# A change to a kernel

A Trainium2 kernel in raw Bass. Each change is traced through the code before it is run; then its result is given, and at the end why.

## The inputs

From the reference program:

~~~python
D_MODEL = 1024
BATCH = 1
SEQ = 256
DEPTH = 1
HEAD_DIM = 64
A_Q_HEADS = 8
A_KV_HEADS = 2
A_WINDOW = 128
B_GROUPS = ((128, 1), (512, 4), (2048, 16))
B_HEADS_PER_GROUP = 8
A_WIDTH = A_Q_HEADS * HEAD_DIM
B_WIDTH = B_HEADS_PER_GROUP * HEAD_DIM
N_BRANCHES = 2
N_BUCKETS = 32
MAX_DISTANCE = 1024
REL_HEADS = A_Q_HEADS + len(B_GROUPS) * B_HEADS_PER_GROUP
PROJ_SIZES = (A_WIDTH, A_KV_HEADS * HEAD_DIM, A_KV_HEADS * HEAD_DIM,
              len(B_GROUPS) * B_WIDTH, len(B_GROUPS) * B_WIDTH, len(B_GROUPS) * B_WIDTH,
              A_WIDTH, B_WIDTH, N_BRANCHES * D_MODEL)
IN_WIDTH = sum(PROJ_SIZES)
EPS = 1e-6
NEG_INF = -1e30
DEPTH_2 = 2
BRANCH_W = D_MODEL // 2
N_BRANCH = 3
NSA_HEADS = 8
NSA_GROUPS = 2
NSA_HPG = NSA_HEADS // NSA_GROUPS
NSA_DH = BRANCH_W // NSA_HEADS
NSA_KV = NSA_GROUPS * NSA_DH
CMP_BLOCK = 32
CMP_STRIDE = 16
CMP_HIDDEN = 2 * NSA_DH
SEL_BLOCK = 64
SEL_TOPK = 8
WINDOW = 512
Q_BLOCK = 128
RET_HEADS = 4
RET_DK = RET_DV // 2
def setup_inputs(seed=0):
    out = dict(first_inputs(seed))
    for name, value in second_inputs(seed + 1).items():
        if name != "x":
            out[name + "_2"] = value
    return out
def setup_inputs(seed=0):
    import zlib
    import numpy as np
    out = dict(_drawn_inputs(seed))
    spreads = {}
    factors = {'norm_gain': 8.0,
     'q_norm_a': 8.0,
     'k_norm_a': 8.0,
     'q_norm_b': 8.0,
     'k_norm_b': 8.0,
     'sink_a': 8.0,
     'b_merge': 8.0,
     'cmp_pe_k_2': 29.328,
     'ret_gn_2': 23.12,
     'conv_b_2': 162.706,
     'conv_ln_b_2': 51.696,
     'rel_table_2': 8.0,
     'norm_mix_2': 8.0,
     'cmp_w1_k_2': 8.0,
     'cmp_w2_k_2': 8.0,
     'cmp_pe_v_2': 8.0,
     'cmp_w1_v_2': 8.0,
     'cmp_w2_v_2': 8.0,
     'conv_w_2': 5.464,
     'conv_ln_g_2': 50.353,
     'norm_mlp_2': 8.0}
    for name, (base, spread) in spreads.items():
        noise = np.random.default_rng([zlib.crc32(name.encode()), seed]).standard_normal(out[name].shape)
        drawn = base * np.exp(spread * noise) if base else spread * noise
        out[name] = jnp.asarray(drawn.astype(out[name].dtype))
    for name, factor in factors.items():
        out[name] = (out[name] * factor).astype(out[name].dtype)
    return out
~~~

## The kernel

This version passes the check below. Parts that the changes do not touch are left out, as marked.

~~~python
from contextlib import ExitStack
import numpy as np
import concourse.bass as bass
from concourse import mybir
F32 = mybir.dt.float32
F32R = mybir.dt.float32r
ALU = mybir.AluOpType
ACT = mybir.ActivationFunctionType
AX = mybir.AxisListType
P = 128
TOKENS, D = 256, 1024
NB = TOKENS // P
KC = D // P
HD = 64
H = 8
# ... lines 16 to 20 left out
LAYERS = 2
GROUPS = ((128, 1), (512, 4), (2048, 16))
N_CMP, CMP_STRIDE, CMP_LEN = 15, 16, 32
TAPS = 31
RET_H = 4
FF_PANELS = 8
TOEP = 3 * P
RUN = 2 * P
A_ROW, B_ROW = 2 * 3 * RUN, 2 * 5 * RUN
ROW = A_ROW + B_ROW + 512
# ... lines 31 to 110 left out
BIAS_AT = {("qa", KC - 1): 0, **{("kava", k): k + 1 for k in range(KC)}}
# ... lines 112 to 125 left out
    def __init__(self, names, buffers, before=None):
        self.before = before or [0] * buffers
# ... lines 128 to 133 left out
        self.after = count
# ... lines 135 to 140 left out
    def turn(self, kind, name):
        t = self.turns[kind]
        b, before = t.at[name]
        return b, before if self.l is None else self.l * t.each[b] + before
# ... lines 145 to 183 left out
LOW_OF_BRANCH = (AREA_2["yc"], AREA_2["brT_lo"], within("L", 0, 1024))
# ... lines 185 to 190 left out
def block_kernel(nc, a, out):
    ctx = ExitStack()
    with ctx:
        def sb(name, *shape):
            return ctx.enter_context(nc.sbuf_tensor(name, [P, *shape], F32))
        def sem(name):
            return ctx.enter_context(nc.semaphore(name))
# ... lines 198 to 203 left out
        hT_hi = ctx.enter_context(nc.sbuf_tensor("hT_high", [P, KC, TOKENS], F32R))
        hT_lo = ctx.enter_context(nc.sbuf_tensor("hT_low", [P, KC, TOKENS], F32R))
# ... lines 206 to 218 left out
        heads_out = ctx.enter_context(nc.psum_tensor("heads_out", [P, NB, GROUP * HD], F32))
# ... lines 220 to 241 left out
        def pars(name):
            s, e = PAR_AT[name]
            return par[:, s:e]
# ... lines 245 to 281 left out
        half_used = sem("half_used")
# ... lines 283 to 302 left out
        gate_tanh = sem("gate_tanh_ready")
        merge_sum = sem("merge_bias_added")
        merge_tanh = sem("merge_tanh_ready")
        logits = sem("logits_ready")
        probs = sem("probs_ready")
        pv_done = sem("pv_done")
        group_done = sem("head_group_done")
        group_evicted = sem("head_group_evicted")
# ... lines 311 to 316 stand in the diff
        conv_rstd = sem("conv_rstd_ready")
        conv_normed = sem("conv_normed")
        conv_z = sem("conv_z_tanh_ready")
        blocks_ready = sem("blocks_ready")
        hid_in = sem("gelu_argument_ready")
        hid_tanh = sem("gelu_tanh_ready")
        hid_ready = sem("hidden_ready")
        cmp_logits = sem("compressed_logits_ready")
# ... lines 325 to 350 left out
        def wait_used(eng, part, name):
# ... lines 352 to 356 left out
            else:
                n = used_before(name, part.halves)
                eng.wait_ge(half_used, count(part, PER["half_used"][0], PER["half_used"][1], n + 1))
# ... lines 360 to 373 left out
        def round_half(act, part, n):
            if past_end(part, n):
                return
            name, slot, before, hi = places(part, n)
# ... lines 378 to 381 left out
            if part.l is None and n == 0:
                act.activation(ring_hi[:, hi, 0:w // 2], ring[:, slot, 0:w // 2], ACT.Copy).then_inc(first_high, 1)
                act.activation(ring_hi[:, hi, w // 2:w], ring[:, slot, w // 2:w], ACT.Copy).then_inc(high_ready, 1)
                return
            act.activation(ring_hi[:, hi, 0:w], ring[:, slot, 0:w], ACT.Copy).then_inc(high_ready, 1)
        def index_of(part, half):
            return [h for h, _ in part.halves].index(half)
        def round_after(act, part, *used):
            for half in used:
                round_half(act, part, index_of(part, half) + HI_SLOTS)
        def low_half(g, part, n):
            if past_end(part, n):
                return
            name, slot, _, hi = places(part, n)
# ... lines 396 to 405 left out
            g.tensor_tensor(ring_lo[:, slot, 0:w], ring[:, slot, 0:w], ring_hi[:, hi, 0:w], ALU.subtract).then_inc(low_ready, 1)
# ... lines 407 to 420 left out
        def tile_of(eng, part, name):
            return tile[wait_done(eng, tile_done, part, "tile", name)]
        def panel_of(eng, part, name):
            return panel[wait_done(eng, panel_done, part, "panel", name)]
        def tile_sem(part, name):
            return tile_evicted[part.turn("tile", name)[0]]
# ... lines 427 to 483 left out
        def _(sp):
# ... lines 485 to 546 left out
            sp.dma_start(two("gain"), a["gains"][0].partition_broadcast(P)).then_inc(gain_loaded, 16)
# ... lines 548 to 554 left out
            for l in range(LAYERS):
                part = layer(l)
                for i, (name, p) in enumerate(LAYER_HALVES):
                    if i >= SLOTS:
                        load_half(part, name, a["w_layers"][l * N_HALVES + i])
                    if name == "down0/6":
                        sp.wait_ge(squared, l * 8 + 8)
                        sp.dma_start(two("gain"), a["gains"][l + 1].partition_broadcast(P)).then_inc(gain_loaded, 16)
# ... lines 563 to 577 left out
            for s in range(SLOTS):
                sp.wait_ge(half_loaded[s], 16 * (HALVES_2.after[s] + (LAYERS - 1) * HALVES_2.each[s]))
        @block.tensor
        def _(pe):
# ... lines 582 to 586 left out
            def panel_for(part, name):
                b, before = part.turn("panel", name)
                if part.l is not None or before:
                    pe.wait_ge(panel_evicted[b], before * 2)
                return panel[b], panel_done[b]
# ... lines 592 to 599 left out
            def wait_parts(part, name):
                if name == "qa/0":
                    pe.wait_ge(first_low, 1)
                else:
                    pe.wait_ge(low_ready, count(part, len(FIRST_HALVES), N_HALVES, index_of(part, name) + 1))
                return ring_hi[:, part.turn("high", name)[0], :], ring_lo[:, part.turn("half", name)[0], :]
            def rows_out(part, name, of, halves, width=512, plan=None, step=None, ready=None, after={}):
                ps, done = panel_for(part, name)
                for i, half in enumerate(halves):
                    if ready:
                        ready(i)
                    hi, lo = (w[:, 0:4 * width].rearrange("p (k n) -> p k n", k=4) for w in wait_parts(part, half))
                    for k in range(4):
# ... lines 613 to 615 left out
                        for b in range(NB):
                            high, low = (t[:, 4 * i + k, b * P:(b + 1) * P] for t in of)
                            pe.matmul(ps[:, b, 0:width], high, hi[:, k, :], start=first, stop=False)
                            pe.matmul(ps[:, b, 0:width], high, lo[:, k, :], start=False, stop=False)
                            mm = pe.matmul(ps[:, b, 0:width], low, hi[:, k, :], start=False, stop=last)
                        if last:
                            mm.then_inc(done, 1)
                        elif k == 3:
                            mm.then_inc(half_used, 1)
# ... lines 625 to 627 left out
                        if 4 * i + k in after:
                            after[4 * i + k]()
            def columns_out(part, name):
                ps, done = panel_for(part, name)
                for i in range(2):
                    hi, lo = (w.rearrange("p (k n) -> p k n", k=KC) for w in wait_parts(part, f"{name}/{i}"))
                    for m in range(2):
                        cols, to = slice(m * P, (m + 1) * P), ps[:, i, m * TOKENS:(m + 1) * TOKENS]
                        for k in range(KC):
                            pe.matmul(to, hi[:, k, cols], hT_hi[:, k, :], start=(k == 0), stop=False)
# ... lines 638 to 643 stand in the diff
                    mm = pe.transpose(ps[0:rows, i * P:(i + 1) * P], source(i), ident[:, :])
                mm.then_inc(done, 1)
            def turn_columns(part, name, rows, i, ready, base):
                pe.wait_ge(ready, base + (i + 1))
                for b in range(NB):
                    turn(part, f"{name}{b}{i}", lambda c: rows[:, b, (4 * i + c) * P:(4 * i + c + 1) * P])
            def columns_ready(part, name, i):
                for b in range(NB):
                    wait_evicted(part, f"{name}{b}{i}")
            def project_merged(part, branch, of, last_chunk, base):
                rows_out(part, branch, of, [f"{branch}/0"], after={2: lambda: turn_columns(part, "m", tok, 0, merged, base)})
                rows_out(part, "wo0", of_h, two_halves("wo0"), ready=lambda i: columns_ready(part, "m", i),
                         after={1: lambda: turn_columns(part, "m", tok, 1, merged, base)})
                rows_out(part, "wo1", of_h, two_halves("wo1"), after=last_chunk)
            def turn_next(part, i, b):
                pe.wait_ge(h_ready, next_ready(part, i, b))
                turn(part, f"n{b}{i}", lambda c: tok[:, b, (4 * i + c) * P:(4 * i + c + 1) * P])
            def turn_next_at(part, i, at):
                return {at + b: lambda b=b: turn_next(part, i, b) for b in range(NB)}
            def operand_ready(part, name):
                for b in range(NB):
                    for i in range(2):
                        wait_evicted(part, f"{name}{b}{i}")
# ... lines 667 to 677 left out
            def head_bias_row(i):
# ... lines 679 to 682 left out
                ps, done = tile_for(part, f"bias{i}")
                pe.matmul(ps[0:H, :], tabs[:, t * H:(t + 1) * H], onehot[:, i, :], start=True, stop=True).then_inc(done, 1)
# ... lines 685 to 690 left out
            for n, p in enumerate(FIRST_PANELS[:11]):
                rows_out(part, p, of_h, two_halves(p), 256 if p == "kava" else 512,
                         ready=(lambda i: columns_ready(part, "x", i)) if p == "qa" else None,
                         after={k: lambda i=i: head_bias_row(i) for (q, k), i in BIAS_AT.items() if q == p})
# ... lines 695 to 704 left out
            def scores_first(kind, h, g):
                ps, done = tile_for(part, f"S{kind}{h}{g}")
                for b in range(NB):
                    bs = slice(b * P, (b + 1) * P)
                    if kind == "A":
                        r, c = head_rows(h)
                        mm = pe.matmul(ps[:, b * TOKENS:(b + 1) * TOKENS], qaT[r, c, bs], kaT[r, :], start=True, stop=True)
                        continue
                    r, c = slice(HD * (h % 2), HD * (h % 2) + HD), h // 2
                    if g == 0:
                        mm = pe.matmul(ps[:, b * TOKENS:(b + 1) * TOKENS], qbT[r, 0, c, bs], kbT[r, 0, c, :], start=True, stop=True)
                        continue
                    for j, group in enumerate((2, 1)):
                        s = b * TOKENS + j * P
                        mm = pe.matmul(ps[:, s:s + P], qbT[r, group, c, bs], kbT[r, group, c, bs], start=True, stop=True)
                mm.then_inc(done, 1)
# ... lines 721 to 729 left out
            def step_first(e, u):
                kind, h, n = units[u]
                L = one("L").rearrange("p (s b j) -> p s b j", s=2, b=2)[:, u % 2]
                PT = one("PT").rearrange("p (s g j) -> p s g j", s=2, g=2)[:, u % 2]
# ... lines 734 to 747 left out
                else:
# ... lines 749 to 767 left out
                    mm.then_inc(group_done if u % GROUP == GROUP - 1 else pv_done, 1)
# ... lines 769 to 777 left out
            for l in range(LAYERS):
# ... lines 779 to 795 left out
                PR = two("PR").rearrange("p (h n) -> p h n", h=RET_H)
# ... lines 797 to 800 left out
                def compress(i):
# ... lines 802 to 812 left out
                    mm.then_inc(done, 1)
                def compress_2():
# ... lines 815 to 820 left out
                    mm.then_inc(done, 1)
                def compressed_scores():
                    for g in range(2):
                        ps, done = tile_after(part, f"cmpS{g}", ["cmp2"] if g == 0 else [])
                        for b in range(NB):
                            for i in range(4):
                                r, c = head_rows(4 * g + i)
                                s = (b * 4 + i) * N_CMP
                                mm = pe.matmul(ps[:, s:s + N_CMP], qT[r, c, b * P:(b + 1) * P],
                                               two("kcmpT")[r, g * N_CMP:(g + 1) * N_CMP], start=True, stop=True)
                        mm.then_inc(done, 1)
                def compressed_out():
                    ps, done = panel_for(part, "Oc")
                    wait_evicted(part, "PcT")
                    vblk = two("vblk").rearrange("p (g n) -> p g n", g=2)
                    for b in range(NB):
                        for g in range(2):
                            mm = pe.matmul(ps[:, b, g * 4 * HD:(g + 1) * 4 * HD], PcT[:, 2 * b + g, :], vblk[:, g, :],
                                           start=True, stop=True)
                    mm.then_inc(done, 1)
                def ret_scores(h):
                    ps, done = tile_after(part, f"R{h}", transposed("rot") if h == 0 else [])
                    r = slice(HD * (h % 2), HD * (h % 2) + HD)
                    pe.matmul(ps[:, 0:TOKENS], rT[r, 2 + h // 2, 0:P], rT[r, h // 2, :], start=True, stop=True)
                    pe.matmul(ps[:, TOKENS:TOKENS + P], rT[r, 2 + h // 2, P:TOKENS], rT[r, h // 2, P:TOKENS],
                              start=True, stop=True).then_inc(done, 1)
                def retention_out():
                    vr = two("vr").rearrange("p (b n) -> p b n", b=2)
                    ps, done = panel_for(part, "Or")
                    bv, before = part.turn("panel", "vr")
                    pe.wait_ge(panel_evicted[bv], before * 2 + 2)
                    for h in range(RET_H):
# ... lines 853 to 856 left out
                        mm = pe.matmul(ps[:, 1, hv], PR[:, h, TOKENS:TOKENS + P], vr[:, 1, hv], start=False, stop=True)
                    mm.then_inc(done, 1)
                def step_layer(e, u):
# ... lines 860 to 863 left out
                    PT = two("PT").rearrange("p (s j) -> p s j", s=2)[:, u % 2]
                    if e == "S":
# ... lines 866 to 869 left out
                        ps, done = tile_for(part, f"S{kind}{h}0")
                        pe.matmul(ps[:, 0:P], qT[r, c, 0:P], kT[r, w, 0:P], start=True, stop=True)
                        pe.matmul(ps[:, P:3 * P], qT[r, c, P:TOKENS], kT[r, w, :], start=True, stop=True).then_inc(done, 1)
# ... lines 873 to 875 left out
                    elif e == "V":
# ... lines 877 to 885 left out
                        mm = pe.matmul(heads_out[:, 1, hd], PT[:, 2 * P:3 * P], vsw[:, 1, s:s + HD], start=False, stop=True)
                        mm.then_inc(group_done if u % GROUP == GROUP - 1 else pv_done, 1)
# ... lines 888 to 912 left out
                    elif e == "cz":
                        for b in range(NB):
                            pe.wait_ge(conv_normed, l * 2 + (b + 1))
                            turn(part, f"cz{b}", lambda c: staged[:, b, 1, c * P:(c + 1) * P])
                    elif e == "y":
                        for b in range(NB):
                            pe.wait_ge(y_ready, l * 2 + (4 + 2))
                            turn(part, f"y{b}", lambda c: two("y").rearrange("p (b n) -> p b n", b=2)[:, b, c * P:(c + 1) * P])
# ... lines 921 to 927 left out
                for name in transposed("oR") + transposed("y"):
                    last[part.turn("tile", name)[0]] = name
                for name in last.values():
                    wait_evicted(part, name)
                for i in range(3):
                    if i == 2:
                        pe.wait_ge(branch_ready, l + 1)
                    for c in range(1 if i == 2 else 2):
# ... lines 936 to 944 stand in the diff
                             ready=lambda i: pe.wait_ge(squared, l * 8 + (i + 1)),
                             after=turn_next_at(part, 0, 8) if c == 1 and l < LAYERS - 1 else {})
        @block.scalar
        def _(act):
            def row_squares(b, n):
                return act.activation(tok[:, b, :], x[:, b, :], ACT.Square, accum_out=ss[:, b:b + 1]).then_inc(squares, 1)
            def evict_next(part, i, b):
                ps = tile_of(act, part, f"n{b}{i}")
                act.activation(hT_hi[:, 4 * i:4 * i + 4, b * P:(b + 1) * P], ps[:, :].rearrange("p (c t) -> p c t", c=4),
# ... lines 954 to 965 left out
            def evict_x(i, b):
                ps = tile_of(act, part, f"x{b}{i}")
# ... lines 968 to 986 left out
            def evict_bias_row(t):
                ps = tile_of(act, part, f"bias{t}")
                if t == 8:
                    to, of = rows[:, A_ROW + B_ROW:ROW], ps[0:H, :]
                else:
                    to = rows_a[:, t] if t < 3 else rows_b[:, t - 3]
                    of = ps[0:H, :].rearrange("p (s j) -> p s j", s=2)
                act.activation(to, of, ACT.Copy).then_inc(tile_sem(part, f"bias{t}"), 1)
# ... lines 995 to 1002 left out
            def evict_heads(n):
                p = NORMED[n]
                col = 8 + gain[p]
                for b in range(NB):
# ... lines 1007 to 1009 left out
                    if p == "kava":
                        to, w = one("kaT")[:, b * P:(b + 1) * P], P
                        src = ps[:, 0:P]
                    else:
# ... lines 1014 to 1016 left out
                        to = area[:, base:base + 1024].rearrange("p (c t) -> p c t", c=4)[:, :, b * P:(b + 1) * P]
                        src = ps[:, :].rearrange("p (c t) -> p c t", c=4)
                    act.activation(to, src, ACT.Identity, scale=first[:, col:col + 1])\
                       .then_inc(tile_sem(part, f"{p}{b}"), 1)
# ... lines 1021 to 1037 left out
            def step_first(e, u):
# ... lines 1039 to 1043 left out
                elif e == "T":
                    PT = one("PT").rearrange("p (s g j) -> p s g j", s=2, g=2)[:, u % 2]
                    if u >= 2:
                        wait_products(act, part, u - 2)
                    for g in range(n):
                        ps = tile_of(act, part, f"T{kind}{h}{g}")
                        act.activation(PT[:, g, :], ps[:, :], ACT.Copy).then_inc(tile_sem(part, f"T{kind}{h}{g}"), 1)
                elif e == "V" and u + 1 < len(units):
                    exp_first(u + 1)
            for n, p in enumerate(FIRST_PANELS[:17]):
# ... lines 1054 to 1065 left out
                if n < len(NORMED):
                    for b in range(NB):
# ... lines 1068 to 1070 left out
                        act.activation(squares_of[:, b, 0:w], ps[:, b, 0:w], ACT.Square, scale=rstd[:, b:b + 1]).then_inc(head_sq, 1)
# ... lines 1072 to 1095 left out
            def evict_merged(part, i):
                for b in range(NB):
                    ps = tile_of(act, part, f"m{b}{i}")
                    if part.l is None:
                        to, of = sorted_columns(hT_hi, i, b), ps[:, :].rearrange("p (c i s) -> p c i s", c=4, s=2)
                    else:
                        to, of = hT_hi[:, 4 * i:4 * i + 4, b * P:(b + 1) * P], ps[:, :].rearrange("p (c t) -> p c t", c=4)
                    act.activation(to, of, ACT.Copy, scale=0.5).then_inc(merged_high, 1)
# ... lines 1104 to 1112 left out
            for l in range(LAYERS):
# ... lines 1114 to 1118 left out
                for b in range(NB):
                    act.activation(tz[:, b, :], ps[:, b, :], ACT.Tanh, scale=rstd_half[:, b:b + 1]).then_inc(gr_tanh, 1)
                round_after(act, part, "gr/1", "cb/0")
                act.wait_ge(conv_gate_in, l + 1)
                act.activation(two("tz"), two("tz"), ACT.Tanh, scale=0.5).then_inc(conv_gate, 1)
# ... lines 1124 to 1127 left out
                for b in range(NB):
                    act.activation(vsw[:, b, :], ps[:, b, 0:256], ACT.Identity, scale=rstd[:, b:b + 1])
                    act.activation(gt[:, b, :], ps[:, b, 256:280], ACT.Tanh, scale=rstd_half[:, b:b + 1]).then_inc(panel_sem(part, "vsg"), 1)
# ... lines 1131 to 1141 left out
                def step_layer(e, u):
# ... lines 1143 to 1145 left out
                    elif e == "T":
                        PT = two("PT").rearrange("p (s j) -> p s j", s=2)[:, u % 2]
# ... lines 1148 to 1150 left out
                        act.activation(PT, ps[:, 0:3 * P], ACT.Copy).then_inc(tile_sem(part, f"T{kind}{h}0"), 1)
                    elif e == "V" and u + 1 < len(units):
                        exp_layer(u + 1)
                    elif e == "cmpHv":
                        act.wait_ge(hid_in, l + 1)
                        act.activation(two("ht"), two("hy"), ACT.Tanh, scale=GELU_C).then_inc(hid_tanh, 1)
                    elif e == "rot":
                        for b in range(NB):
                            ps = tile_of(act, part, f"rot{b}")
                            act.activation(rT[:, :, b * P:(b + 1) * P], ps[:, :].rearrange("p (c t) -> p c t", c=4), ACT.Copy)\
                               .then_inc(tile_sem(part, f"rot{b}"), 1)
                    elif e == "cmp2":
# ... lines 1163 to 1169 left out
                        c.then_inc(tile_sem(part, "cmp2"), 1)
# ... lines 1171 to 1174 left out
                    elif e == "PcT":
                        ps = tile_of(act, part, "PcT")
                        act.activation(two("PcT"), ps[:, :], ACT.Copy).then_inc(tile_sem(part, "PcT"), 1)
                    elif e == "y":
                        for b in range(NB):
                            ps = tile_of(act, part, f"y{b}")
                            act.activation(branch_parts(0)[0][:, :, b * P:(b + 1) * P], ps[:, :].rearrange("p (c t) -> p c t", c=4),
                                           ACT.Copy, scale=0.5).then_inc(y_high, 1)
                    elif e == "cz":
                        for b in range(NB):
                            ps = tile_of(act, part, f"cz{b}")
                            for c in range(4):
                                i = act.activation(z[:, c, b * P:(b + 1) * P], ps[:, c * P:(c + 1) * P], ACT.Identity,
                                                   scale=lnh[:, 0, c:c + 1], bias=lnh[:, 1, c:c + 1])
                            i.then_inc(tile_sem(part, f"cz{b}"), 1)
                        act.drain()
                        act.activation(two("tz"), two("z"), ACT.Tanh).then_inc(conv_z, 1)
                for p in LAYER_WIDE:
                    for s in range(KC):
                        if s == 4:
                            round_after(act, part, *(["vr/0", "w1v"] if p == "vr" else [f"{p}/0"]))
                        for e, u in LAYER_PLAN[p, s]:
                            step_layer(e, u)
                    if p == "qkr":
                        round_after(act, part, "qkr/1", "w1k")
                        continue
                    ps = panel_of(act, part, p)
                    for b in range(NB):
                        if p == "vr":
                            act.activation(two("vr").rearrange("p (b n) -> p b n", b=2)[:, b, :], ps[:, b, :], ACT.Identity,
                                           scale=rstd[:, b:b + 1]).then_inc(panel_sem(part, p), 1)
                        else:
                            i = int(p[2])
                            act.activation(mgt[:, i, b, :], ps[:, b, :], ACT.Tanh, scale=rstd_half[:, b:b + 1])\
                               .then_inc(panel_sem(part, p), 1)
                    round_after(act, part, f"{p}/1")
                round_after(act, part, "br00/0", "br01/0", "br10/0", "br11/0", "br20/0")
# ... lines 1212 to 1218 stand in the diff
                sq = two("sq").rearrange("p (s n) -> p s n", s=2)
                for i in range(FF_PANELS):
                    round_after(act, part, f"ff{i}/0")
                    act.wait_ge(squares_full, l * 8 + (i + 1))
                    act.activation(hidden_parts()[0][:, 4 * i:4 * i + 4, :], sq[:, i % 2, :].rearrange("p (k t) -> p k t", k=4),
                                   ACT.Copy).then_inc(squares_high, 1)
                    round_after(act, part, f"ff{i}/1")
                round_after(act, part, *[f"down0/{i}" for i in range(FF_PANELS)], "down1/0", "down1/1")
# ... lines 1227 to 1229 left out
                round_after(act, part, *[f"down1/{i}" for i in range(2, FF_PANELS - 1)])
                if l < LAYERS - 1:
                    finish_next(part)
                round_after(act, part, f"down1/{FF_PANELS - 1}")
            act.wait_ge(x_updated, X_UPDATES)
# ... lines 1235 to 1237 left out
        def _(v):
# ... lines 1239 to 1248 left out
            def lows_to(part, half):
                until = index_of(part, half) + HI_SLOTS + 1
                for n in range(lows[0], until):
                    low_half(v, part, n)
                lows[0] = until
            def operand_parts(part, tiles, b, i, gain):
                ps = tile_of(v, part, f"{tiles}{b}{i}")
                bs = slice(b * P, (b + 1) * P)
                v.tensor_tensor(hT_hi[:, 4 * i:4 * i + 4, bs], ps[:, :].rearrange("p (c t) -> p c t", c=4),
                                gain[:, 4 * i:4 * i + 4].unsqueeze(2).broadcast_to([P, 4, P]), ALU.mult)
                v.drain()
                for c in range(4):
                    k = 4 * i + c
                    e = v.scalar_tensor_tensor(hT_lo[:, k, bs], ps[:, c * P:(c + 1) * P], gain[:, k:k + 1],
                                               hT_hi[:, k, bs], ALU.mult, ALU.subtract)
                e.then_inc(tile_sem(part, f"{tiles}{b}{i}"), 1)
            def outputs_low(part, name, to, scale, base):
                for b in range(NB):
                    ps = tile_of(v, part, f"{name}{b}")
                    v.wait_ge(y_high, base + (b + 1))
                    bs = slice(b * P, (b + 1) * P)
                    v.scalar_tensor_tensor(to[1][:, :, bs], ps[:, :].rearrange("p (c t) -> p c t", c=4), scale,
                                           to[0][:, :, bs], ALU.mult, ALU.subtract).then_inc(tile_sem(part, f"{name}{b}"), 1)
            def low_tile(part, name, i, b, scale):
                ps = tile_of(v, part, f"{name}{b}{i}")
                ks, bs = slice(4 * i, 4 * i + 4), slice(b * P, (b + 1) * P)
                if part.l is None:
                    lo, of, hi = sorted_columns(hT_lo, i, b), ps[:, :].rearrange("p (c i s) -> p c i s", c=4, s=2), sorted_columns(hT_hi, i, b)
                else:
                    lo, of, hi = hT_lo[:, ks, bs], ps[:, :].rearrange("p (c t) -> p c t", c=4), hT_hi[:, ks, bs]
                v.scalar_tensor_tensor(lo, of, scale, hi, ALU.mult, ALU.subtract).then_inc(tile_sem(part, f"{name}{b}{i}"), 1)
# ... lines 1280 to 1283 left out
            def first_low_tile(i, b):
                v.wait_ge(x_high, 2 * i + b + 1)
                ps = tile_of(v, part, f"x{b}{i}")
                bs = slice(b * P, (b + 1) * P)
# ... lines 1288 to 1291 left out
                e.then_inc(tile_sem(part, f"x{b}{i}"), 1)
# ... lines 1293 to 1305 left out
            def logits_first(u):
# ... lines 1307 to 1315 left out
                for g in range(n):
# ... lines 1317 to 1325 left out
                    e.then_inc(tile_sem(part, f"S{kind}{h}{g}"), 1)
# ... lines 1327 to 1343 left out
            for n, p in enumerate(FIRST_PANELS[:17]):
# ... lines 1345 to 1376 left out
                elif p in ("ga", "gb"):
# ... lines 1378 to 1380 left out
                    to = one("sga" if p == "ga" else "sgb").rearrange("p (b n) -> p b n", b=2)
# ... lines 1382 to 1402 left out
            def merge(part, branches, mgt, base):
                for i in range(branches):
                    for c in range(2):
                        ps = panel_of(v, part, f"br{i}{c}")
                        cs = slice(c * 512, (c + 1) * 512)
                        if i or c:
                            lows_to(part, f"br{i if c else i - 1}{1 - c}/0")
# ... lines 1410 to 1414 left out
                            else:
                                v.scalar_tensor_tensor(g, g, 1.0, ps[:, b, :], ALU.add, ALU.mult)\
                                 .then_inc(panel_sem(part, f"br{i}{c}"), 1)
                        if i:
                            v.drain()
                            for b in range(NB):
                                g = mgt[:, 2 * i + c, b, :]
                                e = v.tensor_tensor(tok[:, b, cs], tok[:, b, cs], g, ALU.add)
                            if i == branches - 1:
# ... lines 1424 to 1430 stand in the diff
                    if scale is None:
                        v.tensor_tensor(x[:, b, cs], x[:, b, cs], ps[:, b, :], ALU.add).then_inc(panel_sem(part, name), 1)
                    else:
                        v.scalar_tensor_tensor(x[:, b, cs], ps[:, b, :], scale[:, b:b + 1], x[:, b, cs], ALU.mult, ALU.add)\
                         .then_inc(panel_sem(part, name), 1)
# ... lines 1436 to 1441 stand in the diff
                v.tensor_tensor(tok[:, b, cs], x[:, b, cs], two("gain")[:, cs], ALU.mult).then_inc(h_ready, 1)
            def next_low(part, c):
                bd = 1 if part.l is None else part.l + 2
                for b in range(NB):
                    v.wait_ge(x_high, 4 * bd + 2 * c + b + 1)
                    ps = tile_of(v, part, f"n{b}{c}")
                    ks, bs = slice(4 * c, 4 * c + 4), slice(b * P, (b + 1) * P)
                    v.tensor_tensor(hT_lo[:, ks, bs], ps[:, :].rearrange("p (c t) -> p c t", c=4), hT_hi[:, ks, bs],
                                    ALU.subtract).then_inc(tile_sem(part, f"n{b}{c}"), 1)
            def next_columns(part, name, c, scale=None):
                add_columns(part, name, c, scale, split=c == 1)
# ... lines 1453 to 1456 left out
            lows_to(part, "mg3/1")
# ... lines 1458 to 1460 left out
            lows_to(part, "wo0/0")
            v.wait_ge(x_again, 16)
            next_columns(part, "wo0", 0)
# ... lines 1464 to 1477 left out
            for l in range(LAYERS):
# ... lines 1479 to 1496 left out
                R = two("R")
                v.tensor_copy(R, tile_of(v, part, "rs")[:, 0:TOKENS]).then_inc(tile_sem(part, "rs"), 1)
# ... lines 1499 to 1553 left out
                for i in range(2):
                    for g in range(2):
                        lo = kcP[:, i, g, :].rearrange("p (n j s) -> p j n s", j=8, s=2)
# ... lines 1557 to 1564 left out
                v.tensor_tensor(parts(AREA_2["blk"], 0, 960), two("blk"), blk_hi, ALU.subtract).then_inc(blocks_ready, 1)
# ... lines 1566 to 1571 left out
                PR = two("PR").rearrange("p (h n) -> p h n", h=RET_H)
# ... lines 1573 to 1623 left out
                def compressed_logits():
                    for g in range(2):
# ... lines 1626 to 1631 left out
                        e.then_inc(tile_sem(part, f"cmpS{g}"), 1)
# ... lines 1633 to 1637 left out
                    v.tensor_tensor(Lc[:, :, :, :], Lc[:, :, :, :], cmx[:, :, :].unsqueeze(3).broadcast_to([P, 2, H, N_CMP]),
                                    ALU.subtract).then_inc(cmp_logits, 1)
# ... lines 1640 to 1649 left out
                def decayed(h):
# ... lines 1651 to 1653 left out
                    v.tensor_tensor(PR[:, h, TOKENS:TOKENS + P], ps[:, TOKENS:TOKENS + P], decay[:, h, 0:P], ALU.mult)\
                     .then_inc(tile_sem(part, f"R{h}"), 1)
# ... lines 1656 to 1682 left out
                def step_layer(e, u):
# ... lines 1684 to 1692 left out
                    elif e == "cmpHk":
                        ps = tile_of(v, part, e)
                        v.tensor_copy(hx[:, 0:30], ps[:, 0:30]).then_inc(tile_sem(part, e), 1)
# ... lines 1696 to 1707 left out
                    elif e == "oR":
                        for b in range(NB):
                            ps = tile_of(v, part, f"oR{b}")
                            hi, lo = branch_parts(1)
                            bs = slice(b * P, (b + 1) * P)
# ... lines 1713 to 1718 left out
                            r.then_inc(tile_sem(part, f"oR{b}"), 1)
                    elif e == "y":
                        outputs_low(part, "y", branch_parts(0), 0.5, l * 2 + 4)
                    elif e == "cv":
# ... lines 1723 to 1730 left out
                        for b in range(NB):
                            v.tensor_scalar(staged[:, b, 1, :], pss[b][:, :], cna[:, b, 0:1], crs[:, b:b + 1], ALU.subtract, ALU.mult)
                            v.drain().then_inc(tile_sem(part, f"cv{b}"), 1)
                            v.sem_inc(conv_normed, 1)
                before_wide = ["vsg/1", "w1k", "vr/1", *[f"{p}/1" for p in LAYER_WIDE[2:]]]
                for i, p in enumerate(LAYER_WIDE):
                    for s in range(KC):
                        if s == 2:
                            lows_to(part, before_wide[i])
                        elif s == 6:
                            lows_to(part, "w1v" if p == "vr" else f"{p}/0")
# ... lines 1742 to 1745 left out
                    elif p == "mg1":
                        retention_norm()
                lows_to(part, "mg5/1")
                v.wait_ge(conv_z, l + 1)
                v.scalar_tensor_tensor(two("z"), two("tz"), 1.0, two("z"), ALU.add, ALU.mult)
                v.drain()
                hi, lo = parts(AREA_2["brT"], 2048, 1024), parts(LOW_OF_BRANCH[2], 0, 1024)
                v.tensor_copy(hi, two("z"))
# ... lines 1754 to 1765 stand in the diff
                    ks = slice(4 * i, 4 * i + 4)
                    v.wait_ge(squares_high, l * 8 + (i + 1))
                    v.tensor_tensor(lo[:, ks, :], sq[:, i % 2].rearrange("p b (k t) -> p (b k) t", k=2), hi[:, ks, :],
                                    ALU.subtract).then_inc(squared, 1)
                for i in range(FF_PANELS):
                    lows_to(part, f"ff{i}/0")
                    if i >= 2:
                        v.drain()
# ... lines 1774 to 1779 left out
                    lows_to(part, f"ff{i}/1")
# ... lines 1781 to 1783 left out
                for i in range(FF_PANELS - 1):
                    lows_to(part, f"down0/{i}")
                update = next_columns if l < LAYERS - 1 else add_columns
# ... lines 1787 to 1803 left out
        def _(g):
            def inverse_root(to, of, scale, out_sem, shape_power):
# ... lines 1806 to 1808 left out
                g.tensor_tensor(to, to, shape_power, ALU.pow).then_inc(out_sem, 1)
# ... lines 1810 to 1835 left out
PAIRS = [0, 4, 1, 5, 2, 6, 3, 7]
# ... lines 1837 to 1890 left out
    cols = {"qa": w[:, 0:512].reshape(D, H, HD)[:, PAIRS].reshape(D, 512), "kava": w[:, 512:768]}
# ... lines 1892 to 1909 left out
        cols = {"q": w[:, 0:512].reshape(D, H, HD)[:, PAIRS].reshape(D, 512),
                "k4": np.concatenate([k["kc"], k["vc"], k["ks"], k["kw"]], 1),
                "vsg": np.concatenate([k["vs"], k["vw"], w[:, 1280:1304]], 1),
                "qkr": w[:, 1304:1816], "vr": w[:, 1816:2328], "gr": w[:, 2328:2840],
                "ca": w[:, 2840:3352], "cb": w[:, 3352:3864]}
# ... lines 1915 to 1939 left out
    gains = np.stack([np.concatenate([f[n][0], f[n][0]]) for n in ("q_norm_a", "k_norm_a", "q_norm_b", "k_norm_b")], 1)
# ... lines 1941 to 1944 left out
        gains=np.concatenate([f["norm_mix_2"], f["norm_final_2"][None]]), ident=np.eye(P, dtype=np.float32), onehot=position_table(),
# ... lines 1946 to 1959 left out
~~~

## The check

Each version is built for the chip and then run in the instruction-level simulator with its race detector on. The run must end, and the outputs must be finite and agree with the reference within bounds. A version can fail by a data race, a semaphore race, a deadlock, NaN or inf, wrong values, a read of memory that it has not written, or a refusal by the build. The simulator fills memory that was never written with NaN and refuses most reads of bytes that still belong to an earlier tile.

## Change 1, to the kernel above

~~~diff
--- before.py
+++ after.py
@@ -311,6 +311,8 @@
         y_ready = sem("y_ready")
         merged = sem("merged_ready")
         x_updated = sem("x_updated")
+        z_ready = sem("last_columns_updated")
+        z_high = sem("high_part_of_last_columns_ready")
         cw_ready = sem("half_weights_ready")
         conv_ready = sem("conv_sum_ready")
         conv_stats = sem("conv_stats_ready")
@@ -638,6 +640,24 @@
                             pe.matmul(to, hi[:, k, cols], hT_lo[:, k, :], start=False, stop=False)
                             mm = pe.matmul(to, lo[:, k, cols], hT_hi[:, k, :], start=False, stop=(k == KC - 1))
                     mm.then_inc(half_used if i == 0 else done, 1)
+            def columns_out_by_chunks(part, name, before_last, after):
+                ps, done = panel_for(part, name)
+                parts_of = [[w.rearrange("p (k n) -> p k n", k=KC) for w in wait_parts(part, f"{name}/{i}")] for i in range(2)]
+                for group in range(2):
+                    if group:
+                        before_last()
+                    for i in range(2):
+                        hi, lo = parts_of[i]
+                        for m in range(2):
+                            cols, to = slice(m * P, (m + 1) * P), ps[:, i, m * TOKENS:(m + 1) * TOKENS]
+                            for k in range(4 * group, 4 * group + 4):
+                                pe.matmul(to, hi[:, k, cols], hT_hi[:, k, :], start=(k == 0), stop=False, skip_group_check=True)
+                                pe.matmul(to, hi[:, k, cols], hT_lo[:, k, :], start=False, stop=False, skip_group_check=True)
+                                mm = pe.matmul(to, lo[:, k, cols], hT_hi[:, k, :], start=False, stop=(k == KC - 1), skip_group_check=True)
+                            if group == 0 and 2 * i + m in after:
+                                after[2 * i + m]()
+                        if group:
+                            mm.then_inc(half_used if i == 0 else done, 1)
             def turn(part, name, source, n=4, rows=P):
                 ps, done = tile_for(part, name)
                 for i in range(n):
@@ -936,9 +956,13 @@
                         rows_out(part, f"br{i}{c}", branch_parts(i), [f"br{i}{c}/0"])
                 project_merged(part, "br21", branch_parts(2),
                                {3: lambda: turn_columns(part, "z", x, 0, x_updated, l * 4 + 2)}, l * 2 + 2)
-                turn_columns(part, "z", x, 1, x_updated, l * 4 + 2)
-                operand_ready(part, "z")
-                for i in range(FF_PANELS):
+                def turn_last(b):
+                    pe.wait_ge(z_ready, l * NB + b + 1)
+                    turn(part, f"z{b}1", lambda c: x[:, b, (4 + c) * P:(5 + c) * P])
+                columns_ready(part, "z", 0)
+                columns_out_by_chunks(part, "ff0", lambda: columns_ready(part, "z", 1),
+                                      {b: lambda b=b: turn_last(b) for b in range(NB)})
+                for i in range(1, FF_PANELS):
                     columns_out(part, f"ff{i}")
                 for c in range(2):
                     rows_out(part, f"down{c}", hidden_parts(), [f"down{c}/{i}" for i in range(FF_PANELS)],
@@ -1212,7 +1236,15 @@
                 evict_merged(part, 0)
                 round_after(act, part, "br21/0")
                 evict_merged(part, 1)
-                round_after(act, part, "wo0/0", "wo0/1", "wo1/0", "wo1/1")
+                round_after(act, part, "wo0/0", "wo0/1", "wo1/0")
+                gains = pars("mlp")
+                for b in range(NB):
+                    ps = tile_of(act, part, f"z{b}1")
+                    for c in range(4):
+                        k = 4 + c
+                        act.activation(hT_hi[:, k, b * P:(b + 1) * P], ps[:, c * P:(c + 1) * P], ACT.Identity, scale=gains[:, k:k + 1])\
+                           .then_inc(z_high, 1)
+                round_after(act, part, "wo1/1")
                 act.wait_ge(x_updated, l * 4 + 4)
                 for b in range(NB):
                     row_squares(b, 0)
@@ -1424,7 +1456,7 @@
                                 e.then_inc(merged, 1)
                                 merged_low(part, c, base)
                 lows_to(part, f"br{branches - 1}1/0")
-            def add_columns(part, name, c, scale=None, split=False):
+            def add_columns(part, name, c, scale=None, split=False, ready=None):
                 ps = panel_of(v, part, name)
                 cs = slice(c * 512, (c + 1) * 512)
                 for b in range(NB):
@@ -1436,6 +1468,8 @@
                     if split:
                         v.drain()
                         gain_columns(part, c, b)
+                    if ready:
+                        v.drain().then_inc(ready, 1)
                 v.drain().then_inc(x_updated, 1)
             def gain_columns(part, c, b):
                 cs = slice(c * 512, (c + 1) * 512)
@@ -1754,12 +1788,24 @@
                 v.drain()
                 v.tensor_tensor(lo, two("z"), hi, ALU.subtract).then_inc(branch_ready, 1)
                 merge(part, 3, two("mgt").rearrange("p (i b n) -> p i b n", i=6, b=2), l * 4 + 4)
-                for c in range(2):
-                    lows_to(part, f"wo{c}/0")
-                    add_columns(part, f"wo{c}", c)
-                    for b in range(NB):
-                        operand_parts(part, "z", b, c, pars("mlp"))
-                    lows_to(part, f"wo{c}/1")
+                lows_to(part, "wo0/0")
+                add_columns(part, "wo0", 0)
+                for b in range(NB):
+                    operand_parts(part, "z", b, 0, pars("mlp"))
+                lows_to(part, "wo0/1")
+                lows_to(part, "wo1/0")
+                add_columns(part, "wo1", 1, ready=z_ready)
+                gains = pars("mlp")
+                for b in range(NB):
+                    ps = tile_of(v, part, f"z{b}1")
+                    bs = slice(b * P, (b + 1) * P)
+                    for c in range(4):
+                        k = 4 + c
+                        v.wait_ge(z_high, (l * NB + b) * 4 + c + 1)
+                        e = v.scalar_tensor_tensor(hT_lo[:, k, bs], ps[:, c * P:(c + 1) * P], gains[:, k:k + 1], hT_hi[:, k, bs],
+                                                   ALU.mult, ALU.subtract)
+                    e.then_inc(tile_sem(part, f"z{b}1"), 1)
+                lows_to(part, "wo1/1")
                 hi, lo = hidden_parts()
                 sq = two("sq").rearrange("p (s b n) -> p s b n", s=2, b=2)
                 def squares_low(i):
~~~

### Trace

1. The hunks, in order.
   - (a) Two new semaphores: `z_ready` and `z_high`.
   - (b) A new PE routine `columns_out_by_chunks`. It uses one panel `ps`, both halves of a weight panel, `hT_hi`/`hT_lo`, `half_used` and panel done, with `skip_group_check=True`.
   - (c) The PE layer tail. Transposes z01 and z11 move inside ff0's first group of chunks; ff1 to ff7 keep `columns_out`.
   - (d) ACT now writes `hT_hi` chunks 4..7 from tiles z01/z11 with `z_high` increments, and rounding after `wo1/1` moves behind that.
   - (e) `add_columns` gains `ready`, with one drain and increment per b.
   - (f) DVE handles wo0 and wo1 separately. For z{b}1 it writes only `hT_lo`, after `z_high`.

2. `z_ready` counts. DVE runs `v.drain().then_inc(ready, 1)` once per b, so 2 per layer. PE waits `l * NB + b + 1`: layer 0 waits 1 and 2, layer 1 waits 3 and 4. The wait for b=0 is met after x[:,0,512:1024] is written and drained. The transpose reads `x[:, b, (4 + c) * P:(5 + c) * P]`, columns 512..1023. The count and the data agree.

3. `z_high` counts. ACT increments once per (b,c), so 8 per layer. DVE waits `(l * NB + b) * 4 + c + 1`: in layer 0, b=0 waits 1..4 and b=1 waits 5..8; layer 1 starts at 9 and ends at 16. Only ACT increments, in FIFO order, each increment attached to the write that DVE then reads. DVE alone increments the tile's eviction semaphore, after its last read, and by then `z_high` shows ACT's four reads done. Reuse of the tile is covered.

4. Does ACT overwrite `hT_hi` chunks 4..7 while wo1 still reads the merged operand there? The tile z{b}1 is transposed by PE after all wo1 matmuls, and MATMULs complete in program order. `tile_of(act, ...)` waits for that transpose, so the old readers are finished. `hT_lo` is protected the same way.

5. Does PE read new chunks too early? Group 0 covers k=0..3, after `columns_ready(part, "z", 0)`. Group 1 covers k=4..7, after `columns_ready(part, "z", 1)`, whose increments come from DVE's final low write. That closes both parts of the operand.

6. Could the up-front waits deadlock? `parts_of` waits for the low parts of `ff0/0` and `ff0/1` before z01 is transposed. DVE prepares lows up to `index_of(half) + HI_SLOTS`. Before the z loop its last call is `lows_to(part, "wo1/0")`. The halves from there run wo1/0, wo1/1, ff0/0, ff0/1, so the call reaches ff0/1 only with HI_SLOTS of at least 3. With 2, `low_ready` for ff0/1 would come from `lows_to(part, "wo1/1")`, behind `z_high`, behind ACT's wait on z01, behind PE: a cycle. The definition of HI_SLOTS is left out.

7. The printed schedule gives a hint. In the layer, DVE calls `lows_to` for `qkr/0` at qkr's chunk 6 and next for `w1k` at vr's chunk 2. ACT's rounding order is qkr/0, qkr/1, w1k, vr/0, w1v, vr/1. PE needs vr/0 from vr's chunk 0. Reach from qkr/0 to vr/0 is exactly 3, and from w1k to vr/1 is also 3. With only 2, DVE would have to pass the planned steps of vr's chunks 0 and 1 before PE could begin vr. This points to 3 slots, so ff0/1 is prepared in time. ACT agrees: `round_after(..., "wo1/0")` reaches the same half before it waits for z01. The cycle remains possible but unlikely.

8. ACT and DVE both read the bank of tile z{b}1. After `z_high` reaches 1, DVE reads columns 0..127 while ACT may read columns 128..255. Both are reads, so no bytes race. The Trainium skill's PSUM page says that two engines reading one bank and quadrant together raise a collision on the chip. Whether the check reports read against read is not settled by the printed lines, so this stays a lesser risk.

9. Now the accumulation in `ps`. `rows_out` writes `ps[:, b, 0:width]` with width 512 in fp32, so each middle index is one bank of 2 KiB. The new routine writes `ps[:, i, m * TOKENS:(m + 1) * TOKENS]`: m=0 is columns 0..255 and m=1 is columns 256..511 of the same bank i.

10. By hand for i=0, group 0. With m=0, k=0 has `start=True`, clears the bank's bits, overwrites columns 0..255 and sets their bits; the rest of k=0..3 accumulates. Columns 0..255 now hold the sum S0 over chunks 0..3. With m=1, k=0 has `start=(k == 0)`, again True. The Trainium skill's PSUM page states that such a matmul clears the written-bits over the whole 2 KiB bank on the quadrants written, leaving data alone. All 128 partitions are written, so the bits of columns 0..255 are now clear while S0 remains as data. Then columns 256..511 gain their bits and their own partial sum S1.

11. i=1 does the same in the other bank. After group 0, in each bank the m=0 half has clear bits and the m=1 half has set bits.

12. Group 1, i=0, m=0, k=4: `start=(k == 0)` is False. The bits of columns 0..255 are clear, so the first matmul, high times `hT_hi`, overwrites S0 and sets the bits. The next two products at k=4 and all of k=5..7 add. The result is the sum over chunks 4..7 only. For m=1 the bits are still set, since no start occurs in group 1, so S1 is kept and the result is complete.

13. Does anything restore S0? The interleaved `turn_last` transposes write tiles, not this panel. `skip_group_check=True` changes no flag of the matmul. The old `columns_out` ran k=0..7 for m=0 before m=1 started, so its clear came after a finished sum; the new nesting removes exactly that. S0 is lost for i=0 and i=1, in both layers.

14. Effect: for ff0, two of the four 128-row hidden blocks use only half of the 1024-long contraction. The overwritten values are written, finite memory, so no NaN follows. They pass through the squared activation and the down projection into every output column. Half of a contraction missing is no rounding error.

15. Remaining releases. In group 1, i=0 increments `half_used` and i=1 increments the panel's done semaphore, once each as before. Both halves stay held until then. The final `x_updated` still reaches `l * 4 + 4`.

16. Weighing. The lost partial sums occur on every schedule and raise no error of their own. The deadlock depends on an unseen constant that the schedule suggests is 3, and the shared reads of step 8 depend on how the check treats two reads. The forecast is a run that ends with finite but wrong outputs.

Verdict before the run: it gives wrong values (chance of passing: 4 in 100).

### Result

The version failed with a data race.

~~~text
PsumBankConflict: PSUM bank conflict (core 0): DVE READ(tile1) and the earlier Activation READ(tile1) both use PSUM bank 1, partitions 0-31, and nothing orders them: the earlier instruction is Activation instruction #343 and engine DVE is only synchronized with Activation instructions through #340.
Prior Instruction I-8642 : ACT Activation out=[dt.float32r@hT_high_set+1792:[[2048, 128], [1, 128]]] in=[dt.float32@tile1_set+384:[[512, 128], [1, 128]], 0, dt.float32@par_set+7:[[372, 128], [1, 1]], 0] func=ActivationFunctionType.Identity  update:S[high_part_of_last_columns_ready]++1
Current Instruction I-10453 : DVE TensorScalarPtr wait:S[high_part_of_last_columns_ready]>=1 out=[dt.float32r@hT_low_set+1024:[[2048, 128], [1, 128]]] in=[dt.float32@tile1_set:[[512, 128], [1, 128]], dt.float32@par_set+4:[[372, 128], [1, 1]], dt.float32r@hT_high_set+1024:[[2048, 128], [1, 128]]] op0=AluOpType.mult reverse0=False op1=AluOpType.subtract reverse1=False apply_transpose=False is_tensor_scalar_addr=False is_scalar_tensor_tensor=True is_tensor_tensor_scan=False negate_second_output=False 
~~~

## Trying a fix

Step 8 found this. Activation #343 reads tile1 from column 384, so it is c=3; DVE's wait for `z_high` at 1 covers only #340, c=0. The wait must count all four reads. The start flag of steps 10 to 13 is mended too.

~~~diff
--- before.py
+++ after.py
@@ -652,5 +652,5 @@
                             cols, to = slice(m * P, (m + 1) * P), ps[:, i, m * TOKENS:(m + 1) * TOKENS]
                             for k in range(4 * group, 4 * group + 4):
-                                pe.matmul(to, hi[:, k, cols], hT_hi[:, k, :], start=(k == 0), stop=False, skip_group_check=True)
+                                pe.matmul(to, hi[:, k, cols], hT_hi[:, k, :], start=(k == 0 and m == 0), stop=False, skip_group_check=True)
                                 pe.matmul(to, hi[:, k, cols], hT_lo[:, k, :], start=False, stop=False, skip_group_check=True)
                                 mm = pe.matmul(to, lo[:, k, cols], hT_hi[:, k, :], start=False, stop=(k == KC - 1), skip_group_check=True)
@@ -1802,5 +1802,5 @@
                     for c in range(4):
                         k = 4 + c
-                        v.wait_ge(z_high, (l * NB + b) * 4 + c + 1)
+                        v.wait_ge(z_high, (l * NB + b) * 4 + 4)
                         e = v.scalar_tensor_tensor(hT_lo[:, k, bs], ps[:, c * P:(c + 1) * P], gains[:, k:k + 1], hT_hi[:, k, bs],
                                                    ALU.mult, ALU.subtract)
~~~

Waits of 4 and 8, then 12 and 16, put each DVE read after all four ACT reads of its tile. One start per bank keeps the m=0 sums; m=1 finds cleared bits and overwrites once. ACT's reads never wait for these DVE reads, so no cycle is added. The failing run reached DVE's z loop, which speaks against the deadlock of step 6. A further conflict in left-out lines remains possible. Chance of passing: 88 in 100.

The patched version passed the check.

The pass confirms the two edits together; neither was tested alone, and the patched version was not run on a chip. The wait cures the conflict, giving up the overlap of ACT and DVE within one tile. "ACT's reads never wait for these DVE reads" is false across layers: PE passes `columns_ready(part, "z", 1)`, which needs them, before layer 1. Within one tile it holds.

## Why change 1 failed

The deciding rule is in the message and in the Trainium skill's PSUM page: two engines may not use one bank and quadrant together, reads against reads included. That page measured ScalarE reads against VectorE reads: the error came on 20 of 20 executes, and colliding readers mostly got wrong data. Before the change, `operand_parts` made DVE the only reader of the z tiles.

The trace in hindsight. Step 8 found the pair and then ranked it low: "Both are reads, so no bytes race ... this stays a lesser risk". It left open whether the check reports two reads; the result shows that it does, and counts them as a data race. Step 3 had already written down the per-chunk waits that leave three ACT reads unordered at DVE's first read.

The printed `outputs_low` of the `y` tiles shows a safe form: DVE's wait for `y_high` stands before its one read of the tile and counts ACT's one read of the whole tile. Step 16 ranked the faults wrongly, because the conflict arises at DVE's first z{b}1 read, before outputs are compared.

The second fault, in steps 10 to 13, follows from the zero-region rule, but the failing version stopped before it could show. The patched version does not have it. The possible deadlock of steps 6 and 7 did not appear: the patched version keeps that order of waits and ends.

To carry over. When a change splits the reading of one PSUM tile between ScalarE and VectorE, check that every read by one engine is ordered before or after every read by the other of the same bank and quadrant, because disjoint columns and read-only access give no protection.
